# A change to a kernel

A Trainium2 kernel in Tile. Each change is traced through the code before it is run; then its result is given, and at the end why.

## The inputs

From the reference program:

~~~python
D_MODEL = 2048
BATCH = 1
SEQ = 512
DEPTH = 1
CHUNK = 64
EPS = 1e-6
A_HEADS = 8
A_HEAD_DIM = 128
A_WIDTH = A_HEADS * A_HEAD_DIM
B_HEADS = 8
B_HEAD_DIM = 128
B_WIDTH = B_HEADS * B_HEAD_DIM
Q_RANK = 512
KV_RANK = 256
IDX_HEADS = 16
IDX_DIM = 128
TOPK_MAX = 256
Q_BLOCK = 128
REL_BUCKETS = 32
REL_MAX_DIST = 128
SPLIT_SIZES = (A_WIDTH, A_WIDTH, A_WIDTH, A_WIDTH,
               Q_RANK, KV_RANK, IDX_DIM, IDX_HEADS, B_WIDTH,
               D_MODEL, D_MODEL)
SPLIT_POINTS = tuple(sum(SPLIT_SIZES[:i + 1]) for i in range(len(SPLIT_SIZES) - 1))
IN_WIDTH = sum(SPLIT_SIZES)
kernel_name = 'hgrn2_dsa_gated_hybrid_block'
F32 = jnp.float32
_drawn_inputs = setup_inputs
def setup_inputs(seed: int = 0) -> dict:
    key = jax.random.key(seed)
    ks = jax.random.split(key, 20)
    nrm = lambda k, shape, scale: jax.random.normal(k, shape, F32) * scale
    return {
        'x': nrm(ks[0], (BATCH, SEQ, D_MODEL), 1.0),
        'norm_w': 1.0 + nrm(ks[1], (DEPTH, D_MODEL), 0.02),
        'w_in': nrm(ks[2], (DEPTH, D_MODEL, IN_WIDTH), D_MODEL ** -0.5),
        'lb_table': nrm(ks[3], (DEPTH + 1, A_WIDTH), 0.1),
        'gnorm_a': 1.0 + nrm(ks[4], (DEPTH, A_HEAD_DIM), 0.02),
        'q_norm_w': 1.0 + nrm(ks[5], (DEPTH, Q_RANK), 0.02),
        'kv_norm_w': 1.0 + nrm(ks[6], (DEPTH, KV_RANK), 0.02),
        'w_uq': nrm(ks[7], (DEPTH, Q_RANK, B_WIDTH), Q_RANK ** -0.5),
        'w_qidx': nrm(ks[8], (DEPTH, Q_RANK, IDX_HEADS * IDX_DIM), Q_RANK ** -0.5),
        'w_ukv': nrm(ks[9], (DEPTH, KV_RANK, 2 * B_WIDTH), KV_RANK ** -0.5),
        'kidx_norm_w': 1.0 + nrm(ks[10], (DEPTH, IDX_DIM), 0.02),
        'kidx_norm_b': nrm(ks[11], (DEPTH, IDX_DIM), 0.02),
        'w_pa': nrm(ks[12], (DEPTH, A_WIDTH, D_MODEL), A_WIDTH ** -0.5),
        'w_pb': nrm(ks[13], (DEPTH, B_WIDTH, D_MODEL), B_WIDTH ** -0.5),
        'w_out': nrm(ks[14], (DEPTH, D_MODEL, D_MODEL), D_MODEL ** -0.5),
        'rel_bias': nrm(ks[15], (REL_BUCKETS, B_HEADS), 0.5),
        'final_norm_w': 1.0 + nrm(ks[16], (D_MODEL,), 0.02),
    }
def setup_inputs(seed=0):
    import zlib
    import numpy as np
    out = dict(_drawn_inputs(seed))
    spreads = {}
    factors = {'norm_w': 4.827,
     'lb_table': 8.0,
     'gnorm_a': 8.0,
     'q_norm_w': 8.0,
     'kv_norm_w': 8.0,
     'kidx_norm_w': 8.0,
     'kidx_norm_b': 8.0,
     'rel_bias': 3.052,
     'final_norm_w': 2.902}
    for name, (base, spread) in spreads.items():
        noise = np.random.default_rng([zlib.crc32(name.encode()), seed]).standard_normal(out[name].shape)
        drawn = base * np.exp(spread * noise) if base else spread * noise
        out[name] = __import__('jax').numpy.asarray(drawn.astype(out[name].dtype))
    for name, factor in factors.items():
        out[name] = (out[name] * factor).astype(out[name].dtype)
    return out
~~~

## The kernel

This version passes the check below. Parts that the changes do not touch are left out, as marked.

~~~python
import math
from collections import deque
from contextlib import ExitStack
from types import SimpleNamespace
import numpy as np
import concourse.bass as bass
import concourse.tile as tile
from concourse import mybir
from concourse._compat import with_exitstack
import concourse._compat as _compat
START_ORDER = """
        tu00 tu01 sq00 y00 tu02 sq01 y01 tu03 y02 xh00 y03 fh0 xl00 xh01 hh00 fl0 xh03 lh00 fh1 xl01
# ... lines 13 to 31 left out
FR = mybir.dt.float32r
AF = mybir.ActivationFunctionType
OP = mybir.AluOpType
# ... lines 35 to 37 left out
T, D = 512, 2048
NK = D // 128
# ... lines 40 to 44 left out
STILL, MOVED, RANK = 16, 48, 16
# ... lines 46 to 48 left out
def hybrid_block(ctx, tc, x, norm_w, w_in, lb_table, gnorm_a, q_norm_w, kv_norm_w, w_uq,
# ... lines 50 to 52 left out
    V, A, G, PE, SP = nc.vector, nc.scalar, nc.gpsimd, nc.tensor, nc.sync
    x2, out2 = x[0], out[0]
    w_in, w_uq, w_qidx, w_ukv = w_in[0], w_uq[0], w_qidx[0], w_ukv[0]
    w_pa, w_pb, w_out = w_pa[0], w_pb[0], w_out[0]
    const = ctx.enter_context(tc.tile_pool(name="const", bufs=1))
    wpool = ctx.enter_context(tc.tile_pool(name="weights", bufs=3))
    xpool = ctx.enter_context(tc.tile_pool(name="xt", bufs=1))
    mmp = ctx.enter_context(tc.tile_pool(name="mmp", bufs=4, space=PSUM))
    sdp = ctx.enter_context(tc.tile_pool(name="sdp", bufs=4, space=PSUM))
    dram = ctx.enter_context(tc.tile_pool(name="scratch", bufs=1, space=DRAM))
# ... lines 63 to 65 left out
    def split(hi, lo, src):
        A.activation(hi, src, AF.Copy)
        V.tensor_tensor(lo, src, hi.bitcast(F32), op=OP.subtract)
    def mm3(ps, lh, ll, rh, rl, first, last):
        PE.matmul(ps, lh, rh, start=first, stop=False, skip_group_check=True)
        PE.matmul(ps, lh, rl, start=False, stop=False, skip_group_check=True)
        PE.matmul(ps, ll, rh, start=False, stop=last, skip_group_check=True)
    def mm(ps, l, r, first, last):
        PE.matmul(ps, l, r, start=first, stop=last, skip_group_check=True)
# ... lines 75 to 84 left out
    c_qw, c_kvw, c_iw, c_ib, c_gw = cols[:, 16:20], cols[:, 20:22], cols[:, 22:23], cols[:, 23:24], cols[:, 24:25]
# ... lines 86 to 92 left out
    cq_d = dram.tile([4, 128, T], F32, name="cq_d")
# ... lines 94 to 97 left out
    def enter(name, side=None, space=None):
        cm = tc.tile_pool(name=name, bufs=1, side=side, reuse_waits="tile")
# ... lines 100 to 103 left out
    R = SimpleNamespace(load=0.0, chunk=0)
# ... lines 105 to 107 left out
    def load(i):
        parts, kc, n = specs[i][:3]
        t = wpool.tile([128, WCAP], F32, name="wr", bufs=2)
        v = t[:, :kc * n].rearrange("p (k n) -> p k n", k=kc)
        for lo, hi, src in parts:
            SP.dma_start(v[:, :, lo:hi], src.rearrange("(k p) n -> p k n", p=128))
        raws[i] = t
    def load_ahead():
        while issued[0] < min(issued[1] + 2, len(specs)):
            load(issued[0])
# ... lines 118 to 120 left out
    def pair_sums(t, at):
        b = t.rearrange("p (q n) -> p q n", q=4)
        sv = R.g.tile([128, 4, 256], F32, name="sv", bufs=R.sv)
        vh, vl = (a.rearrange("p (q n) -> p q n", q=4) for a in weight_places(at))
        V.tensor_tensor(sv[:, 0:2, :], b[:, 1:3, :], b[:, 0:1, :].to_broadcast([128, 2, 256]), op=OP.add)
        V.tensor_tensor(sv[:, 2, :], sv[:, 1, :], b[:, 1, :], op=OP.add)
        V.tensor_tensor(sv[:, 3, :], sv[:, 2, :], b[:, 3, :], op=OP.add)
        bh = R.g.tile([128, 3, 256], FR, name="bh", bufs=3)
        bl = R.g.tile([128, 3, 256], FR, name="bl", bufs=3)
        A.activation(bh, b[:, 1:4, :], AF.Copy)
        for i in (0, 2):
            A.activation(vh[:, i:i + 2, :], sv[:, i:i + 2, :], AF.Copy)
        V.tensor_tensor(bl, b[:, 1:4, :], bh.bitcast(F32), op=OP.subtract)
        V.tensor_tensor(vl, sv, vh.bitcast(F32), op=OP.subtract)
        return bh, bl, vh, vl
    def prep(i):
        while issued[1] < min(i + 3, len(specs)):
# ... lines 138 to 143 left out
            _, kc, n = specs[j][:3]
# ... lines 145 to 149 left out
            hi, lo = weight_places(*specs[j][3:] or (0,))
            split(hi[:, :kc * n], lo[:, :kc * n], t[:, :kc * n])
            halves[j] = tuple(a[:, :kc * n].rearrange("p (k n) -> p k n", k=kc) for a in (hi, lo))
            issued[1] += 1
    def high_parts(i):
# ... lines 155 to 159 left out
        _, kc, n = specs[j][:3]
        t = raws.pop(j)[:, :kc * n]
        hi, lo = (a[:, :kc * n] for a in weight_places(*specs[j][3:] or (0,)))
        A.activation(hi, t, AF.Copy)
        def low_parts():
            V.tensor_tensor(lo, t, hi.bitcast(F32), op=OP.subtract)
            halves[j] = tuple(a.rearrange("p (k n) -> p k n", k=kc) for a in (hi, lo))
# ... lines 167 to 184 left out
    def drain(name):
        lane = lanes[name]
        while lane:
            for _ in lane[0]:
# ... lines 189 to 191 left out
    def feat_job(src, col, ntile, nk, kc, rhs, evac, before=None, width=T, after=None, place=0,
                 often=False, late_lows=False):
        at = len(specs)
        n = ntile * 128
        for k in range(0, nk, kc):
            specs.append(([(0, n, src[k * 128:(k + kc) * 128, col:col + n])], kc, n, place))
        def run():
            if before:
                before()
            ps = [mmp.tile([128, T], F32, name="acc")[:, 0:width] for _ in range(ntile)]
            for i in range(nk // kc):
                low_parts = high_parts(at + i) if late_lows else prep(at + i)
                wh, wl = halves.pop(at + i)
                for c in range(ntile):
                    for k in range(kc):
                        kk = i * kc + k
                        rh, rl = rhs(kk)
                        s = slice(c * 128, c * 128 + 128)
                        mm3(ps[c], wh[:, k, s], wl[:, k, s], rh, rl, kk == 0, kk == nk - 1)
                        if often and k == 1:
                            pump()
                    if kk == nk - 1 and not late_lows:
                        evac(c, ps[c])
                    if ntile < 4 or c % 2:
                        pump()
                    if kk == nk - 1 and late_lows:
                        evac(c, ps[c])
                    if low_parts and not c:
                        low_parts()
                if after and i in after:
                    after[i]()
        jobs.append(run)
# ... lines 224 to 227 left out
    def x_rhs(k):
        return xh[k // 4][:, k % 4, :], xl[k // 4][:, k % 4, :]
    def start():
        R.v0 = enter("v0")
        R.x = enter("sums")
# ... lines 233 to 240 left out
        R.ys = [R.x.tile([128, 2048], F32, name=f"y{g}", tag=f"s{4 + g}").rearrange(
            "p (t j n) -> p t j n", t=4, j=4) for g in range(4)]
# ... lines 243 to 250 left out
        raw = [None] * 4
# ... lines 252 to 255 left out
        def load_w(i):
            raw[i] = p0.tile([128, 4, 272], F32, name=f"fr{i}")
            for o, c0, c1 in ((0, 2048, 2304), (256, 4992, 5008)):
                SP.dma_start(raw[i][:, :, o:o + c1 - c0],
                             w_in[i * 512:(i + 1) * 512, c0:c1].rearrange("(k p) n -> p k n", p=128))
# ... lines 261 to 271 left out
        def keep_busy(n):
            for _ in range(n):
# ... lines 274 to 288 left out
        def sq_(t, i):
            A.activation(sq, xs[t][i], AF.Square, accum_out=factor(t, i))
# ... lines 291 to 296 left out
        def sc(t, i):
            if t == 2:
                V.tensor_scalar(xs[t][i], xs[t][i], factor(t, 3), None, op0=OP.mult)
            else:
                A.activation(xs[t][i], xs[t][i], AF.Copy, scale=factor(t, 3))
# ... lines 302 to 309 left out
        def y(t, g):
            V.tensor_tensor(y_of(t, g), pts[t, g].rearrange("p (j t) -> p j t", j=4),
                            wc[:, g * 4:g * 4 + 4, None].to_broadcast([128, 4, 128]), op=OP.mult)
        def high(t, g):
            A.activation(xh[g][:, :, tokens(t)], y_of(t, g), AF.Copy)
        def low(t, g):
            V.tensor_tensor(xl[g][:, :, tokens(t)], y_of(t, g), xh[g][:, :, tokens(t)].bitcast(F32), op=OP.subtract)
        def fh(g):
            A.activation(wh[g], raw[g], AF.Copy)
        def fl(g):
            V.tensor_tensor(wl[g], raw[g], wh[g].bitcast(F32), op=OP.subtract)
# ... lines 321 to 326 left out
        def take_v(t):
            A.activation(v[:, t, :], accs[t][:, 0:256], AF.Copy, scale=factor(t, 3) if t < 2 else 1.0)
        def take_widx(t):
            if t < 2:
                V.tensor_scalar(widx[:, t, :], accs[t][:, 256:272], factor(t, 3), None, op0=OP.mult)
            else:
                V.tensor_copy(widx[:, t, :], accs[t][:, 256:272])
        def dg(t):
            spreads[t] = diag, p0.tile([128, 128], F32, name=f"rrow{t}", tag=("rrow", "nw")[t]), None
            V.tensor_scalar(spreads[t][0], ident, factor(t, 3), None, op0=OP.mult)
# ... lines 337 to 341 left out
        def sy(t, g):
            V.tensor_tensor(y_of(t, g), y_of(t, g), spreads[t][1][:, None, :].to_broadcast([128, 4, 128]), op=OP.mult)
        split_weights = {}
        def weights_high(i):
            t = raws.pop(i)
            _, kc, n = specs[i][:3]
            split_weights[i] = t[:, :kc * n], *(a[:, :kc * n] for a in weight_places(*specs[i][3:]))
            A.activation(split_weights[i][1], split_weights[i][0], AF.Copy)
        def weights_low(i):
            t, hi, lo = split_weights[i]
            V.tensor_tensor(lo, t, hi.bitcast(F32), op=OP.subtract)
            halves[i] = tuple(a.rearrange("p (k n) -> p k n", k=specs[i][1]) for a in (hi, lo))
# ... lines 354 to 368 left out
        for word in START_ORDER.split():
# ... lines 370 to 375 left out
    def open_branches():
        R.v = enter("values")
        R.s = enter("shared")
        R.q = enter("idx", side="right")
        R.M = R.s.tile([128, 1280], F32, name="M")
        R.ckh = R.s.tile([128, 2, T], FR, name="ckh")
        R.ckl = R.s.tile([128, 2, T], FR, name="ckl")
        R.ident = R.s.tile([128, 128], F32, name="ident")
        R.levels = R.s.tile([128, 6, 32], U8, name="levels")
# ... lines 385 to 388 left out
        R.i = enter("norms")
        R.ckv = R.i.tile([128, 2, T], F32, name="ckv")
        for p in (3, 2):
            for n in "fkq":
                hg[p, n] = place(p, [128, 2, T], F32, "h" + n, "h" + n)
        lanes["hgrn"].append(early_gen())
    def t5_gen():
# ... lines 396 to 401 left out
        SP.dma_start(rb[0:32], rel_bias)
        raw = R.i.tile([128, 384], F32, name="nt", bufs=2)
        SP.dma_start(raw, c_buckets)
        yield
        yield
        A.activation(oh, raw, AF.Copy)
        split(*rbs, rb)
        yield
        ps = bank("t5")
        for i, r in enumerate(rbs):
            mm(ps[:H, :384], r, oh, i == 0, i == 1)
        V.tensor_copy(far, ps[:H, 0:1])
        V.tensor_scalar(tl, ps[:H, :384], far, None, op0=OP.subtract)
        late[1].append(lambda: SP.dma_start(t5_d, tl))
        for _ in range(4):
            yield
        for h in range(0, H, 2):
            SP.dma_start(bh_d[:, h * 384:h * 384 + 768],
                         bass.AP(tensor=t5_d.tensor, offset=t5_d.offset + h * 384, ap=[[0, 128], [1, 768]]))
            yield
    def lb_gen():
        mx = R.i.tile([128, H], F32, name="mx")
        V.tensor_tensor(mx, cols[:, 0:8], cols[:, 8:16], op=OP.max)
        V.tensor_sub(lb, cols[:, 0:8], mx)
        V.tensor_sub(oml, cols[:, 8:16], mx)
        A.activation(lb, lb, AF.Exp)
        A.activation(oml, oml, AF.Exp)
        V.tensor_add(oml, lb, oml)
        V.reciprocal(oml, oml)
        V.tensor_tensor(lb, lb, oml, op=OP.mult)
        V.tensor_scalar(oml, lb, -1.0, 1.0, op0=OP.mult, op1=OP.add)
        yield
    def kx_evac(c, ps):
        t = R.i.tile([128, T], F32, name="kx")
        A.activation(t, ps, AF.Copy)
        late[1].append(lambda: SP.dma_start(kx_d, t))
    def ckv_evac(c, ps):
        t = R.i.tile([128, T], F32, name=f"ck{c}")
        A.activation(t, ps, AF.Copy)
        late[1].append(lambda: SP.dma_start(ckv_d[c], t))
    def rstd_row(ps, width, r=None):
        r = R.i.tile([128, T], F32, name="rr") if r is None else r
        A.activation(r, ps, AF.Ln, bias=eps, scale=1.0 / width)
        A.activation(r, r, AF.Exp, scale=-0.5)
        return r
    def chunk(*ks):
# ... lines 448 to 480 stand in the diff
        SP.dma_start(t, kx_d)
        yield
        yield from chunk(2)
        split(*parts, t)
        yield
        ps = row_sums(*parts)
        yield
# ... lines 488 to 494 stand in the diff
        ps = row_sums(*parts)
        yield
        yield from chunk(0)
        A.activation(ps, ps, AF.Ln, bias=eps, scale=1.0 / 128)
        A.activation(ps, ps, AF.Exp, scale=-0.5)
        yield from chunk(1)
        V.scalar_tensor_tensor(t, t, c_iw, ps, op0=OP.mult, op1=OP.mult)
        V.tensor_scalar(t, t, c_ib, None, op0=OP.add)
        yield from chunk(2)
# ... lines 504 to 516 stand in the diff
        for j in range(n):
            ss.append(R.i.tile([128, T], F32, name="nsq", bufs=2))
            A.activation(ss[j], raw[:, j, :], AF.Square)
            if j:
                V.tensor_add(ss[j], ss[j - 1], ss[j])
        yield
        sh = R.i.tile([128, T], FR, name="sumh")
        sl = R.i.tile([128, T], FR, name="suml")
        split(sh, sl, ss[-1])
        yield
        yield
        ps = bank("ns")
        mm(ps, ones_r, sh, True, False)
        mm(ps, ones_r, sl, False, True)
        r = rstd_row(ps, n * 128)
        yield
        for j in range(n):
            t = R.i.tile([128, T], F32, name="nt", bufs=2)
            V.scalar_tensor_tensor(t, raw[:, j, :], w[:, j:j + 1], r, op0=OP.mult, op1=OP.mult)
            A.activation(hi[:, j, :], t, AF.Copy)
            yield
            V.tensor_tensor(lo[:, j, :], t, hi[:, j, :].bitcast(F32), op=OP.subtract)
            yield
    IDX_SCALE = 16 ** -0.5 * 128 ** -0.5
    waiting = []
    def qidx_evac(h0):
        def evac(c, ps):
            qh = R.q.tile([128, 384], FR, name="qih", bufs=3)
            ql = R.q.tile([128, 384], FR, name="qil", bufs=3)
            split(qh, ql, ps)
            if len(waiting) > 1:
                lanes["misc"].append(waiting.pop(0))
            waiting.append(idx_gen(h0 + c, qh, ql))
        return evac
    def idx_gen(h, qh, ql):
        place = {b: bank("sc")[:, 0:b * 128 + 128] for b in (3, 2, 1)}
        for b in (3, 2, 1):
            s = slice(b * 128 - 128, b * 128)
            n = slice(0, b * 128 + 128)
            mm3(place[b], qh[:, s], ql[:, s], R.kih[:, n], R.kil[:, n], True, True)
        r = R.q.tile([128, 1280], F32, name="relu", bufs=2)
        for b in (3, 2, 1):
            m = slice(MO[b], MO[b] + b * 128 + 128)
            A.activation(r[:, m], place[b], AF.Relu, scale=IDX_SCALE)
        for b in (3, 2, 1):
            m = slice(MO[b], MO[b] + b * 128 + 128)
            w = widx[:, b, h:h + 1]
            if h == 0:
                V.tensor_scalar(R.M[:, m], r[:, m], w, None, op0=OP.mult)
            else:
                V.scalar_tensor_tensor(R.M[:, m], r[:, m], w, R.M[:, m], op0=OP.mult, op1=OP.add)
        yield
    def top_gen():
# ... lines 570 to 573 left out
        for b in (1, 2, 3):
            m = R.M[:, MO[b]:MO[b] + b * 128 + 128]
            for i in range(16):
                while credit <= 0:
                    yield
                    credit += 2.9 - R.load - 0.3 * bool(lanes["norm"])
                credit -= 0.4 + 0.27 * (b + 1)
                m8 = R.s.tile([128, 8], F32, name="m8", bufs=2)
                V.max(m8, m)
                V.match_replace(m, m8, m, GONE)
                if i == 15:
                    V.tensor_scalar(m, m, -2e38, NEG, op0=OP.is_gt, op1=OP.mult)
    def place(p, shape, dtype, name, tag):
        if p == 1 or tag not in ("hf", "hk", "hq"):
            return R.h.tile(shape, dtype, name=name, tag=tag)
        return R.i.tile(shape, dtype, name=name, tag=f"{tag}{p or 3}")
    def ai_job(p, early=False):
        at = len(specs)
        c0 = 2048 + p * 256
        for k in range(0, NK, 4):
            specs.append(([(0, 256, w_in[k * 128:(k + 4) * 128, c0:c0 + 256])], 4, 256, MOVED))
        def run():
            ps = [mmp.tile([128, T], F32, name="acc") for _ in range(2)]
            for i in range(4):
                low_parts = (prep if early else high_parts)(at + i)
                wh, wl = halves.pop(at + i)
                for k in range(4):
                    kk = i * 4 + k
                    rh, rl = x_rhs(kk)
                    for t in range(4):
                        s = slice(t * 128, t * 128 + 128)
                        mm3(ps[t // 2][:, (t % 2) * 256:(t % 2) * 256 + 256], rh[:, s], rl[:, s],
                            wh[:, k, :], wl[:, k, :], kk == 0 and t % 2 == 0, kk == NK - 1)
# ... lines 607 to 610 left out
            if early:
                for i in range(2):
                    t = R.g.tile([128, 2, 256], F32, name=f"c{i}")
                    A.activation(t, ps[i].rearrange("p (t n) -> p t n", t=2), AF.Copy)
                    SP.dma_start(v_d[:, 2 * i:2 * i + 2, :], t)
                return
            v = hg[p, "v"] = R.v.tile([128, 4, 256], F32, name="hv", bufs=2)
            for i in range(2):
                A.activation(v[:, 2 * i:2 * i + 2, :], ps[i].rearrange("p (t n) -> p t n", t=2), AF.Copy)
        jobs.append(run)
    def af_evac(p):
        def evac(c, ps):
            if c == 0:
                hg[p, "f"] = place(p, [128, 2, T], F32, "hf", "hf")
                hg[p, "k"] = place(p, [128, 2, T], F32, "hk", "hk")
            A.activation(hg[p, "f"][:, c, :], ps, AF.Sigmoid)
            forget(p, c)
        return evac
    def forget(p, c):
        f, k, h = hg[p, "f"][:, c, :], hg[p, "k"][:, c, :], 2 * p + c
        A.activation(f, f, AF.Identity, bias=lb[:, h:h + 1], scale=oml[:, h:h + 1])
        A.activation(k, f, AF.Copy, bias=1.0, scale=-1.0)
    def early_gen():
        for p in (3, 2):
            yield
            for i, n in ((1, "f"), (0, "q")):
                SP.dma_start(hg[p, n], qf_d[i, 2 * p - 4:2 * p - 2].rearrange("f p t -> p f t"))
            yield
        SP.dma_start(R.ckv, ckv_d.rearrange("f p t -> p f t"))
        for _ in range(2):
            yield
        for p in (3, 2):
            forget(p, 0)
            yield
            forget(p, 1)
            yield
            A.activation(hg[p, "q"], hg[p, "q"], AF.Copy, scale=128 ** -0.5)
            yield
    def aq_evac(p):
        def evac(c, ps):
            if c == 0:
                hg[p, "q"] = place(p, [128, 2, T], F32, "hq", "hq")
            q = hg[p, "q"][:, c, :]
            A.activation(q, ps, AF.Sigmoid)
            V.scalar_tensor_tensor(q, ps, 128 ** -0.5, q, op0=OP.mult, op1=OP.mult)
            if c == 1:
                lanes["hgrn"].append(hgrn_gen(p))
        return evac
    def hgrn_gen(p):
        f, k, q = (hg[p, n] for n in "fkq")
        near = R.h.tile([128, 8, 32], F32, name="hnear")
        G.memset(near, 0.0)
        if p == 1:
# ... lines 664 to 671 stand in the diff
            if l == 0:
                return a
            names = "p n"[:len(a.shape) * 2 - 3]
            return a.rearrange(f"{names} (b a m) -> {names} b a m", a=2, m=1 << (l - 1))[..., 1, :]
        def scores(l, ps, qf, kf):
            m = 1 << l >> 1
            if l < 6:
                w = 16 if l else 32
                for n in range(8):
                    for h in range(0, 128, 32):
                        s = n * 128 + h
                        mm(ps[h:h + 32, n * w:n * w + w], kf[:, s:s + 32], late_half(qf[:, s:s + 32], l), True, True)
                return
            for n in range(0, 8, 2):
                for h in range(0, 128, 2 * m):
                    for i in range(0, m, 32):
                        for odd in (0, 1):
                            s = (n + odd) * 128 + h
                            o = h + odd * m + i
                            j = s // 2 if l == 6 else s + i
                            mm(ps[o:o + 32, n // 2 * m:n // 2 * m + m], kf[:, j:j + 32],
                               qf[:, s + m:s + 2 * m], True, True)
        def decay(l):
            if l == 0:
                V.tensor_tensor(qs, qf, tot, op=OP.mult)
                return
            m = 1 << (l - 1)
            nb = 1024 // (2 * m)
            qv = qf.rearrange("p (n a m) -> p n a m", a=2, m=m)
            kv = kf.rearrange("p (n a m) -> p n a m", a=2, m=m)
            tv = tot.rearrange("p (n a) -> p n a", a=2)
            qo = qv
            if l == 1:
                qo = qs.rearrange("p (n a m) -> p n a m", a=2, m=m)
                A.activation(qv[:, :, 0, :], qo[:, :, 0, :], AF.Copy)
            V.tensor_tensor(qv[:, :, 1, :], qo[:, :, 1, :],
                            tv[:, :, 0:1].to_broadcast([128, nb, m]), op=OP.mult)
            V.tensor_tensor(kv[:, :, 0, :], kv[:, :, 0, :],
                            tv[:, :, 1:2].to_broadcast([128, nb, m]), op=OP.mult)
        def total(l):
            return total_of(tot, l) if l else tot
        def total_of(tot, l):
            nb = 512 >> (l - 1)
            tv = tot.rearrange("p (n a) -> p n a", a=2)
            nt = R.h.tile([128, nb], F32, name=f"tot{l}", tag=f"tot{l % 2}")
            V.tensor_tensor(nt, tv[:, :, 0], tv[:, :, 1], op=OP.mult)
            return nt
        def keep(l):
            half = 1 << (l - 1)
            qv, kv, qo = (a.rearrange("p (n a m) -> p n a m", a=2, m=half) for a in (qf, kf, qs))
            A.activation(qo[:, :, 1, :], qv[:, :, 1, :], AF.Copy)
            if l == 2:
                out = R.h.tile([128, 1024], F32, name="hks", tag="hS")
                A.activation(out, kf, AF.Copy)
                return out
            if l == 4:
                A.activation(ks.rearrange("p (n a m) -> p n a m", a=2, m=half)[:, :, 0, :],
                             kv[:, :, 0, :], AF.Copy)
                return ks
            out = R.h.tile([128, 512], F32, name="hks", tag="hkd")
            A.activation(out.rearrange("p (n m) -> p n m", m=half), kv[:, :, 0, :], AF.Copy)
            return out
        for l in range(8):
            R.load = (1.2, 2.7, 1.2, 2.7, 1.2, 2.7, 2.4, 1.8)[l]
            if l % 2 == 0:
# ... lines 737 to 739 left out
                if l == 6:
                    S = R.h.tile([128, 8, 128], F32, name="hS")
                    A.activation(S, zero[:, :, None].to_broadcast([128, 8, 128]), AF.Copy)
# ... lines 743 to 760 left out
            else:
                pairs = S.rearrange("p (n a) t -> p n a t", a=2)
                for i in range(2):
                    m = 32 << i
                    for h in range(0, 128, 2 * m):
                        for odd in (0, 1):
                            o = h + odd * m
                            A.activation(pairs[h:h + m, :, odd, h + m:h + 2 * m],
                                         ps[o:o + m, at[i]:at[i] + 4 * m].rearrange("p (n t) -> p n t", n=4),
                                         AF.Copy)
            yield
        tot = after
        R.load = 0.0
        kd = R.h.tile([128, 2, 3, 128], F32, name="hkd")
        for c in range(2):
# ... lines 776 to 778 left out
            A.activation(kd[:, c], pt[:, :384].rearrange("p (j t) -> p j t", j=3), AF.Copy)
        for h in range(0, 128, 32):
            A.activation(S[h:h + 32, :, h:h + 32], near[h:h + 32], AF.Copy)
# ... lines 782 to 786 left out
        R.load = 1.4
        v = hg[p, "v"]
        st = R.h.tile([128, 2, 3, 128], F32, name="hst")
        for c in range(2):
# ... lines 791 to 794 left out
            A.activation(st[:, c, 0, :], pp[:, 0:128], AF.Copy)
            for j in (1, 2):
                V.scalar_tensor_tensor(st[:, c, j, :], st[:, c, j - 1, :],
                                       tot[:, c * 4 + j:c * 4 + j + 1],
                                       pp[:, j * 128:(j + 1) * 128], op0=OP.mult, op1=OP.add)
        yield
        sq = place(p, [128, 2, T], F32, "hk", "hk")
        zs = []
        o = place(p, [128, 2, T], F32, "ho", "hf")
        for c in range(2):
# ... lines 805 to 810 left out
            A.activation(o[:, c], po, AF.Copy)
            A.activation(sq[:, c], po, AF.Square)
            R.load = 0.5 + 0.7 * c
            yield
            zs.append((place(p, [128, T], FR, "hzh", ("hkd", "hst")[c]),
                       place(p, [128, T], FR, "hzl", ("hq", "hS")[c])))
            split(*zs[c], sq[:, c])
        R.load = 0.7
        yield
        R.load = 0.0
# ... lines 821 to 825 left out
        A.activation(sq, sq, AF.Exp, scale=-0.5)
        yield
        R.load = 2.9
        for c in range(2):
            r = sq[:, c]
            V.scalar_tensor_tensor(r, o[:, c], c_gw, r, op0=OP.mult, op1=OP.mult)
            V.tensor_tensor(r, r, gate[:, c], op=OP.mult)
        yield
        R.load = 2.4
        for c in range(2):
            y = [place(p, [128, T], FR, f"hy{i}", (("hkd", "hst"), ("hq", "hf"))[i][c]) for i in range(2)]
            split(*y, sq[:, c])
# ... lines 838 to 840 left out
        R.load = 0.6
    at_ = {}
    def uq_evac(p):
        def evac(c, ps):
            if c == 0:
                at_[p, "q"] = [R.a.tile([128, 2, T], FR, name=f"aq{i}") for i in range(2)]
            hi, lo = (a[:, c, :] for a in at_[p, "q"])
            A.activation(hi, ps, AF.Copy, scale=128 ** -0.5)
            V.scalar_tensor_tensor(lo, ps, 128 ** -0.5, hi.bitcast(F32), op0=OP.mult, op1=OP.subtract)
        return evac
    def ukv_job(p):
        at = len(specs)
        specs.append(([(0, 512, w_ukv[0:256, p * 512:(p + 1) * 512])], 2, 512))
        def run():
            drain("att")
            prep(at)
            wh, wl = halves.pop(at)
            kt = at_[p, "k"] = [R.a.tile([128, 2, T], FR, name=f"ak{i}") for i in range(2)]
            v = at_[p, "v"] = [R.a.tile([128, 4, 256], FR, name=f"av{i}") for i in range(2)]
            for c in range(2):
                ps = mmp.tile([128, T], F32, name="acc")
                s = slice(c * 256, c * 256 + 128)
                for k in range(2):
                    mm3(ps, wh[:, k, s], wl[:, k, s], R.ckh[:, k, :], R.ckl[:, k, :], k == 0, k == 1)
                split(kt[0][:, c, :], kt[1][:, c, :], ps)
            pump()
            for t2 in range(2):
                ps = mmp.tile([128, T], F32, name="acc")
                for k in range(2):
                    for t in range(2):
                        s = slice((t2 * 2 + t) * 128, (t2 * 2 + t + 1) * 128)
                        r = [w[:, k, :].rearrange("p (c a d) -> p c a d", c=2, a=2)[:, :, 1, :]
                             for w in (wh, wl)]
                        o = ps[:, t * 256:(t + 1) * 256].rearrange("p (c d) -> p c d", c=2)
                        mm3(o, R.ckh[:, k, s], R.ckl[:, k, s], r[0], r[1], k == 0 and t == 0, k == 1)
                split(*(a[:, t2 * 2:t2 * 2 + 2, :] for a in v), ps.rearrange("p (t n) -> p t n", t=2))
            lanes["att"].append(att_gen(p))
            pump()
        jobs.append(run)
    def att_bias(h):
        bh = R.a.tile([128, 256], F32, name="bh")
        SP.dma_start(bh, bass.AP(tensor=bh_d.tensor, offset=bh_d.offset + h * 384 + 127,
                                 ap=[[H * 384 - 1, 128], [1, 256]]))
        at_[h, "g"] = R.a.tile([128, T], F32, name="ag", bufs=2)
# ... lines 885 to 893 left out
    def att_scores(p, c, MB):
        (qh, ql), (kh, kl) = at_[p, "q"], at_[p, "k"]
        bA, bB, bC = bank("lA"), bank("lB"), bank("lC")
        place = {3: bA, 2: bB[:, 0:384], 0: bB[:, 384:512], 1: bC[:, 0:256]}
        for b in (3, 2, 0, 1):
            s, n = slice(b * 128, (b + 1) * 128), slice(0, (b + 1) * 128)
            mm3(place[b], qh[:, c, s], ql[:, c, s], kh[:, c, n], kl[:, c, n], True, True)
        P = R.a.tile([128, 1280], F32, name="P")
        mx = R.a.tile([128, 6], F32, name="mx", bufs=2)
        sm = R.a.tile([128, 4], F32, name="sm", bufs=2)
# ... lines 904 to 906 left out
        for b in (3, 2, 0, 1):
            n, o = (b + 1) * 128, MO[b]
            init = GONE
            if b >= 2:
                init = mx[:, 2 + b:3 + b]
                add_max(P[:, o:o + n - 256], place[b][:, 0:n - 256], R.M[:, o:o + n - 256], GONE, init)
            w = min(n, 256)
            add_max(P[:, o + n - w:o + n], place[b][:, n - w:n], MB[:, b, 256 - w:], init, mx[:, b:b + 1])
        V.tensor_scalar(mx[:, 0:4], mx[:, 0:4], -1.0, None, op0=OP.mult)
# ... lines 916 to 923 left out
        for b in (3, 2, 0, 1):
            V.tensor_scalar(blocks[b], blocks[b], sm[:, b:b + 1], None, op0=OP.mult)
        return blocks
    PT_AT = (0, 512, 1024, 896)
    def att_turn(blocks):
        bk = [bank("tA"), bank("tB"), bank("tC")]
        hi = R.a.tile([128, 1280], FR, name="PT")
# ... lines 931 to 936 left out
        for i, o in enumerate((0, 512, 1024)):
            s = slice(o, min(o + 512, 1280))
            split(hi[:, s], lo[:, s], bk[i][:, 0:s.stop - o])
        return hi, lo
    def att_values(p, c, PT):
# ... lines 942 to 949 left out
        V.tensor_tensor(y, po, y, op=OP.mult)
        if p < 3:
            hl = [R.a.tile([128, T], FR, name=f"ay{i}") for i in range(2)]
            split(*hl, y)
            for i in range(2):
                late[1].append(lambda i=i: SP.dma_start(yb_d[i, h], hl[i].bitcast(F32)))
        else:
            split(*(R.yb[i][1][:, h - 4, :] for i in range(2)), y)
    def att_gen(p):
        def rest(n):
            for _ in range(n + (p > 0)):
# ... lines 961 to 968 left out
        P = yield from att_scores(p, 0, MB)
# ... lines 970 to 974 left out
        yield from rest(1)
        PT = att_turn(P)
        yield from rest(2)
        att_values(p, 0, PT)
        P = yield from att_scores(p, 1, MB)
        yield from rest(3)
        PT = att_turn(P)
        yield from rest(2)
        att_values(p, 1, PT)
        yield
    def open_norms():
        R.c = enter("ranks", side="right")
        R.cqh = R.c.tile([128, 4, T], FR, name="cqh")
        R.cql = R.c.tile([128, 4, T], FR, name="cql")
        R.r = enter("raws", side="right")
        R.kih = R.r.tile([128, T], FR, name="kih")
        R.kil = R.r.tile([128, T], FR, name="kil")
        R.rq = R.r.tile([128, T], F32, name="rq")
        R.i = enter("norms", side="right")
    def open_pairs():
# ... lines 995 to 999 left out
        R.g = enter("pairs")
        R.g.tile([128, STILL], F32, name="gap")
        R.sv, R.at = 2, STILL
# ... lines 1003 to 1013 left out
    def pair_gen():
        for g, y in enumerate(R.ys):
            d = R.i.tile([128, 2, 4, 256], F32, name="sv", bufs=2)
# ... lines 1017 to 1019 left out
            V.tensor_tensor(q[0], a21, a22, op=OP.subtract)
            V.tensor_tensor(q[2], a11, a21, op=OP.subtract)
            V.tensor_tensor(q[1], q[0], a11, op=OP.subtract)
            V.tensor_tensor(q[3], q[1], a12, op=OP.add)
            yield
            for i in range(2):
                hi, hi4, lo, lo4 = sums_place(2 * g + i)
                df = d[:, i].rearrange("p q n -> p (q n)")
                split(hi, lo, df[:, 0:768] if hi4 is not None else df)
                if hi4 is not None:
                    split(hi4, lo4, df[:, 768:])
# ... lines 1031 to 1039 left out
    def pair_specs(src, cols, ks, even=-1):
        for k in ks:
            parts = [(i * 256, i * 256 + 256, src[k * 256:(k + 1) * 256, c:c + 256]) for i, c in enumerate(cols)]
# ... lines 1043 to 1045 left out
    def pair_unit(at, n, rhs, evac, tokens_out=False, ahead={}):
        pools7 = [(mmp, "acc"), (sdp, "sd")] * 3 + [(mmp, "acc")]
        ps = [pool.tile([128, 2, 256], F32, name="pp", tag=tag) for pool, tag in pools7]
        for k in range(n):
# ... lines 1050 to 1058 left out
            if k == n - 1:
                evac(ps)
            R.chunk = k
            pump()
            if k in ahead:
                ahead[k]()
    def pair_job(src, cols, n, rhs, evac):
        at = len(specs)
        pair_specs(src, cols, range(n))
        jobs.append(lambda: pair_unit(at, n, rhs, evac))
    def pair_evac(dst, fn):
        def evac(ps):
            p1, p2, p6, p7, p5, p3, p4 = ps
            c11, c12, c21, c22 = (R.g.tile([128, 2, 256], F32, name=f"c{i}") for i in range(4))
            A.activation(c11, p1, AF.Copy)
            V.tensor_tensor(c12, p6, c11, op=OP.add)
            V.tensor_tensor(c11, p2, c11, op=OP.add)
            V.tensor_tensor(c21, p7, c12, op=OP.add)
            V.tensor_tensor(c12, p5, c12, op=OP.subtract)
            V.tensor_tensor(c22, p5, c21, op=OP.subtract)
            V.tensor_tensor(c12, p3, c12, op=OP.add)
            V.tensor_tensor(c21, p4, c21, op=OP.add)
            for c, f, t in ((c12, 0, 0), (c22, 0, 256), (c11, 1, 0), (c21, 1, 256)):
                def store(c=c, f=f, t=t):
                    if fn[f] is not None:
                        A.activation(c, c, fn[f])
                    late[1].append(lambda: SP.dma_start(dst[f][:, :, t:t + 256].rearrange("f p t -> p f t"), c))
                late[1].append(store)
        return evac
    def gate_pair(j):
        fn = AF.Silu if j < 16 else AF.Sigmoid
        pair_job(w_in, [GATE_COL[j], GATE_COL[j] + 256], NK // 2, x_pair,
                 pair_evac([gate_d[j:j + 2], gate_d[j + 2:j + 4]], [fn, fn]))
    GATE_COL = [3072 + j * 128 for j in range(8)] + [5008 + j * 128 for j in range(8)]
    GATE_COL += [6032 + j * 128 for j in range(32)]
    def gate_job(j0, after):
        def evac(c, ps):
            g = R.u.tile([128, T], F32, name="gs", bufs=4)
            A.activation(g, ps, AF.Sigmoid)
            late[1].append(lambda: SP.dma_start(gate_d[j0 + c], g))
        feat_job(w_in, GATE_COL[j0], 4, NK, 2, x_rhs, evac, after=after)
    jobs.append(lambda: enter("top", side="right").tile([128, 8], F32, name="gap"))
    jobs.append(start)
    jobs.append(open_norms)
    lane = lambda name, gen: jobs.append(lambda: lanes[name].append(gen()))
    c_rhs = lambda k: (R.cqh[:, k, :], R.cql[:, k, :])
# ... lines 1105 to 1111 stand in the diff
        lane("norm", gen)
    for j in range(0, 44, 4):
        for p in (2, 3) if j == 16 else ():
            pair_job(w_in, [p * 256, 1024 + p * 256], NK // 2, x_pair,
                     pair_evac([qf_d[i, 2 * p - 4:2 * p - 2] for i in range(2)], [AF.Silu, AF.Sigmoid]))
        gate_pair(j)
    def close_pairs():
        for _ in range(3):
            flush()
        leave("pairs")
        leave("sums")
    jobs.append(close_pairs)
    jobs.append(open_branches)
    for p in range(8):
        feat_job(w_qidx, p * 256, 2, 4, 4, lambda k: (R.cqh[:, k, 128:], R.cql[:, k, 128:]),
                 qidx_evac(2 * p), width=384)
    def end_index():
        lanes["misc"].extend(waiting)
        drain("misc")
        leave("idx")
        leave("raws")
        R.h = enter("hgrn", side="right")
        lanes["hgrn"].extend((hgrn_gen(3), hgrn_gen(2)))
        lanes["norm"].append(norm_gen(R.ckv, 2, c_kvw, R.ckh, R.ckl))
        lanes["t5"].append(t5_gen())
    def open_att():
        drain("norm")
        drain("t5")
        while len(lanes["hgrn"]) > 1:
            for _ in lanes["hgrn"].popleft():
                pass
        flush()
        flush()
        leave("norms")
# ... lines 1146 to 1160 stand in the diff
    ai_job(3)
# ... lines 1162 to 1171 stand in the diff
                SP.dma_start(y[i][h // 4][:, h % 4:h % 4 + 2, :].bitcast(F32),
                             src[i, h:h + 2].rearrange("h p t -> p h t"))
    R.ya, R.yb = ([[], []] for _ in range(2))
    def take_x(y, g):
        for i, a in enumerate(("xh", "xl")):
            n = 4 if g < 2 else 8
            t = xpool.tile([128, n, T], FR, name=f"y{a[1]}", tag=f"{a}{g}")
            y[i].extend(t[:, j:j + 4, :] for j in range(0, n, 4))
    def end_hgrn():
        drain("hgrn")
        flush()
        flush()
        leave("hgrn")
        R.u = enter("us", side="right")
        load_y(R.ya, ya_d, 2, 4)
    gate_job(44, {1: lambda: (take_x(R.ya, 0), load_y(R.ya, ya_d, 0, 2)),
                  3: lambda: (take_x(R.ya, 1), load_y(R.ya, ya_d, 4, 8)),
                  6: end_hgrn, 7: lambda: take_x(R.yb, 2)})
    def y_rhs(name):
        return lambda k: tuple(y[k // 4][:, k % 4, :] for y in getattr(R, name))
    uqkv(1)
    jobs.append(lambda: load_y(R.yb, yb_d, 0, 2))
    mh, ml, mg = [], [], {}
    def load_gates(i, j0):
        for j in range(i + j0, i + j0 + 2):
            mg[j] = R.u.tile([128, T], F32, name="mg", bufs=6)
            SP.dma_start(mg[j], gate_d[j])
    def pa_evac(j0):
        def evac(c, ps):
            g = mg.pop(16 + j0 + c)
            V.tensor_tensor(g, ps, g, op=OP.mult)
            late[1].append(lambda: SP.dma_start(gate_d[16 + j0 + c], g))
        return evac
    def open_merge():
        drain("att")
        flush()
        flush()
        leave("att")
        leave("shared")
        leave("values")
        leave("us")
        leave("ranks")
        R.m = enter("merged")
        R.s2 = enter("sums2")
        R.u = enter("us")
        R.g = enter("pairs", side="right")
        R.sv, R.at = 1, MOVED
# ... lines 1219 to 1221 left out
    def merge_pair(k, u0, u1):
# ... lines 1223 to 1230 left out
        V.tensor_tensor(d[:, 0, :], a21, a22, op=OP.subtract)
        V.tensor_tensor(d[:, 2, :], a11, a21, op=OP.subtract)
        V.tensor_tensor(d[:, 1, :], d[:, 0, :], a11, op=OP.subtract)
        V.tensor_tensor(d[:, 3, :], d[:, 1, :], a12, op=OP.add)
        A.activation(mh[:, 0, :], a11, AF.Copy)
        A.activation(mh[:, 1:3, :], two, AF.Copy)
        A.activation(last[0], a21, AF.Copy)
        yield
        A.activation(sums[:, 0], d, AF.Copy)
        V.tensor_tensor(ml[:, 0, :], a11, mh[:, 0, :].bitcast(F32), op=OP.subtract)
        V.tensor_tensor(ml[:, 1:3, :], two, mh[:, 1:3, :].bitcast(F32), op=OP.subtract)
        V.tensor_tensor(last[1], a21, last[0].bitcast(F32), op=OP.subtract)
# ... lines 1243 to 1245 left out
        V.tensor_tensor(sums[:, 1], d, sums[:, 0].bitcast(F32), op=OP.subtract)
        ms.append([[b[:, i, :] for i in range(3)] + [sums[:, n, i, :] for i in range(4)]
                   for n, b in enumerate((mh, ml))])
        yield
    def pb_evac(j0):
        us = []
        def evac(c, ps):
            j = j0 + c
            g, u = mg.pop(32 + j), mg.pop(16 + j)
            V.tensor_tensor(g, ps, g, op=OP.mult)
# ... lines 1256 to 1259 left out
        return evac
    jobs.append(lambda: load_gates(16, 0))
    for j in range(0, NK, 2):
        if j + 2 < NK:
            jobs.append(lambda j=j: load_gates(16, j + 2))
        feat_job(w_pa, j * 128, 2, H, 4, y_rhs("ya"), pa_evac(j), often=True)
        if j in (4, 8):
            uqkv(j // 4 + 1)
# ... lines 1268 to 1270 left out
    for j in range(0, NK, 2):
        feat_job(w_pb, j * 128, 2, H, 4, y_rhs("yb"), pb_evac(j))
        if j + 2 < NK:
            jobs.append(lambda j=j: (load_gates(32, j + 2), load_gates(16, j + 2)))
    def out_job():
        at = len(specs)
        HALF = NK // 4
# ... lines 1278 to 1280 left out
        def run():
            two = [xpool.tile([128, 2, D], F32, name=f"o{t}", tag=tag) for t, tag in enumerate(("xh2", "xl2"))]
# ... lines 1283 to 1287 left out
            def block_evac(c0):
                def evac(ps):
# ... lines 1290 to 1297 left out
                    A.activation(c12, p1, AF.Copy)
# ... lines 1299 to 1302 left out
                    V.tensor_tensor(c11, p5, c11, op=OP.subtract)
                    V.tensor_tensor(c21, p5, c22, op=OP.subtract)
# ... lines 1305 to 1309 left out
                return evac
# ... lines 1311 to 1335 left out
            def split_kept(i):
                pool, tag = (xpool, ("xh1", "xl0", "xl1")[i]) if i < 3 else (R.s2, "so4")
                both = pool.tile([128, 2, WCAP], FR, name="wk", tag=tag)
                hi, lo = (both[:, j, :] for j in range(2))
                split(hi, lo, wraw[i])
                kept.append([a.rearrange("p (k n) -> p k n", k=2) for a in (hi, lo)])
            def rest(t):
                o = os[t][:, 0:1536]
                junk = R.o.tile([128, 1536], mybir.dt.bfloat16, name="junk")
                A.activation(junk, o, AF.Square, accum_out=ss[:, t, 0:1])
                A.activation(ss[:, t, 3:4], ss[:, t, 0:1], AF.Identity, bias=eps, scale=1.0 / D)
                V.tensor_tensor(o, o, fw[0][:, 0:1536], op=OP.mult)
# ... lines 1348 to 1363 left out
            def use(w, k, t, half=None):
# ... lines 1365 to 1371 left out
                mm3(acc, *m, w[0][:, k % 2, n], w[1][:, k % 2, n], k == 0, k == NK // 2 - 1)
# ... lines 1373 to 1375 left out
            def residual(t, n, acc, i):
                o = os[t][:, n]
                raw = R.o.tile([128, 512], F32, name="last")[:, 0:n.stop - n.start]
                junk = R.o.tile([128, 512], mybir.dt.bfloat16, name="junk2")[:, 0:n.stop - n.start]
                V.tensor_tensor(raw, acc, o, op=OP.add)
                A.activation(junk, raw, AF.Square, accum_out=ss[:, t, i:i + 1])
# ... lines 1382 to 1385 left out
                V.tensor_tensor(o, raw, fw[:, n], op=OP.mult)
            for t in range(4):
                for half in (None,) if t < 3 else (0, 1):
                    for i, w in enumerate(kept):
# ... lines 1390 to 1398 left out
                for n, on_act in ((slice(768, 1408), False), (slice(0, 384), True), (slice(1408, D), False),
                                  (slice(384, 768), True)):
                    if on_act:
                        A.activation(o[:, n], o[:, n], AF.Copy, scale=rt)
                    else:
                        V.tensor_scalar(o[:, n], o[:, n], rt, None, op0=OP.mult)
# ... lines 1405 to 1430 left out
_INS = ['x', 'norm_w', 'w_in', 'lb_table', 'gnorm_a', 'q_norm_w', 'kv_norm_w', 'w_uq', 'w_qidx',
        'w_ukv', 'kidx_norm_w', 'kidx_norm_b', 'w_pa', 'w_pb', 'w_out', 'rel_bias', 'final_norm_w']
_OUTS = [((1, 512, 2048), 'float32')]
def kernel(**inputs):
    import concourse.bacc as _bacc
    from concourse.bass_utils import run_bass_kernel_spmd as _run
# ... lines 1437 to 1445 left out
    for i, (shape, dtype) in enumerate(_OUTS):
# ... lines 1447 to 1452 left out
~~~

## The check

Each version is built for the chip and then run in the instruction-level simulator with its race detector on. The run must end, and the outputs must be finite and agree with the reference within bounds. A version can fail by a data race, a semaphore race, a deadlock, NaN or inf, wrong values, a read of memory that it has not written, or a refusal by the build. The simulator fills memory that was never written with NaN and refuses most reads of bytes that still belong to an earlier tile. Tile gives a tile its slot at its first write; tiles of one tag take their slots in the order in which the code first writes them, while other ready work may be reordered; a deadlock over slots is found when the kernel is built.

## Change 1, to the kernel above

~~~diff
--- before.py
+++ after.py
@@ -448,33 +448,32 @@
         yield
         while R.chunk not in ks:
             yield
-    def spare(i):
-        return R.g.tile([128, 2, 256], F32, name=f"c{i}").rearrange("p a b -> p (a b)")
+    def spare():
+        return R.g.tile([128, 4, 256], F32, name="sv", bufs=R.sv).rearrange("p (j a) b -> p j (a b)", j=2)
     def row_sums(sh, sl):
         ps = bank("ns")
         mm(ps, ones_r, sh, True, False)
         mm(ps, ones_r, sl, False, True)
         return ps
     def q_squares():
-        raw = [R.cqh[:, j, :].bitcast(F32) for j in range(4)]
+        raw = R.cqh.bitcast(F32)
         for j in range(4):
-            SP.dma_start(raw[j], cq_d[j])
+            SP.dma_start(raw[:, j, :], cq_d[j])
         for j in (0, 2):
             yield from chunk(2 + j // 2)
-            s = [spare(j), spare(j + 1)]
-            for i in range(2):
-                A.activation(s[i], raw[j + i], AF.Square)
+            s = spare()
+            A.activation(s, raw[:, j:j + 2, :], AF.Square)
             if j == 0:
-                V.tensor_add(R.rq, *s)
+                V.tensor_add(R.rq, s[:, 0, :], s[:, 1, :])
             else:
-                V.tensor_add(s[0], *s)
-                V.tensor_add(R.rq, R.rq, s[0])
+                V.tensor_add(s[:, 0, :], s[:, 0, :], s[:, 1, :])
+                V.tensor_add(R.rq, R.rq, s[:, 0, :])
+        yield from chunk(2)
+        split(R.cql[:, 0, :], R.cql[:, 1, :], R.rq)
+        yield
+        ps = row_sums(R.cql[:, 0, :], R.cql[:, 1, :])
+        yield
         yield from chunk(0)
-        split(R.cql[:, 0, :], R.cql[:, 1, :], R.rq)
-        yield
-        ps = row_sums(R.cql[:, 0, :], R.cql[:, 1, :])
-        for _ in range(2):
-            yield
         rstd_row(ps, 512, R.rq)
     def kidx_gen():
         t, parts = R.rq, (R.cqh[:, 2, :], R.cql[:, 2, :])
@@ -488,7 +487,7 @@
         yield from chunk(0)
         V.scalar_tensor_tensor(t, ps, -1.0 / 128, t, op0=OP.mult, op1=OP.add)
         yield from chunk(2)
-        s = spare(3)
+        s = spare()[:, 0, :]
         A.activation(s, t, AF.Square)
         split(*parts, s)
         yield
@@ -504,13 +503,15 @@
         split(R.kih, R.kil, t)
         yield
     def q_rows():
-        for j in range(4):
+        for j in (0, 2):
             yield from chunk(2)
-            t = spare(0)
-            V.scalar_tensor_tensor(t, R.cqh[:, j, :].bitcast(F32), c_qw[:, j:j + 1], R.rq, op0=OP.mult, op1=OP.mult)
-            A.activation(R.cqh[:, j, :], t, AF.Copy)
+            t, hi = spare(), R.cqh[:, j:j + 2, :]
+            for i in range(2):
+                V.scalar_tensor_tensor(t[:, i, :], hi[:, i, :].bitcast(F32), c_qw[:, j + i:j + i + 1], R.rq,
+                                       op0=OP.mult, op1=OP.mult)
+            A.activation(hi, t, AF.Copy)
             yield from chunk(3)
-            V.tensor_tensor(R.cql[:, j, :], t, R.cqh[:, j, :].bitcast(F32), op=OP.subtract)
+            V.tensor_tensor(R.cql[:, j:j + 2, :], t, hi.bitcast(F32), op=OP.subtract)
         yield
     def norm_gen(raw, n, w, hi, lo):
         ss = []
@@ -664,8 +665,6 @@
             hg[p, "v"] = R.v.tile([128, 4, 256], F32, name="hv", bufs=2)
             SP.dma_start(hg[p, "v"], v_d)
         qf, kf, tot = (a.rearrange("p c t -> p (c t)") for a in (q, k, f))
-        R.load = 2.4
-        yield
         qs = R.h.tile([128, 1024], F32, name="hqs", tag="hg")
         ks = kf
         def late_half(a, l):
@@ -1105,7 +1104,7 @@
     lane("misc", lb_gen)
     lane("misc", pair_gen)
     feat_job(w_in, 4608, 2, NK, 4, x_rhs, ckv_evac)
-    feat_job(w_in, 4864, 1, NK, 4, x_rhs, kx_evac)
+    feat_job(w_in, 4864, 1, NK, 8, x_rhs, kx_evac, often=True)
     ai_job(1, early=True)
     pair_job(w_in, [4096, 4352], NK // 2, x_pair, pair_evac([cq_d[0:2], cq_d[2:4]], [None, None]))
     for gen in (kidx_gen, q_squares, q_rows):
@@ -1146,15 +1145,12 @@
         R.a = enter("att")
         for n in ("aq0", "av0", "av1", "ak0", "aq1", "ak1"):
             R.a.tile([128, 2, T] if n[1] != "v" else [128, 4, 256], FR, name=n)
-        for c, ps in enumerate(held):
-            uq_evac(0)(c, ps)
     def af_aq(p):
         feat_job(w_in, 1024 + p * 256, 2, NK, 4, x_rhs, af_evac(p), late_lows=True)
         feat_job(w_in, p * 256, 2, NK, 4, x_rhs, aq_evac(p), late_lows=True)
-    def uq_job(p, evac):
-        feat_job(w_uq, p * 256, 2, 4, 4, c_rhs, evac, place=RANK)
     def uqkv(p):
-        uq_job(p, uq_evac(p))
+        feat_job(w_uq, p * 256, 2, 4, 4, c_rhs, uq_evac(p), place=RANK,
+                 before=None)
         ukv_job(p)
     jobs.append(end_index)
     lane("top", top_gen)
@@ -1162,10 +1158,9 @@
     ai_job(2)
     af_aq(0)
     af_aq(1)
-    held = []
-    uq_job(0, lambda c, ps: held.append(ps))
+    af_aq(1)
     jobs.append(open_att)
-    ukv_job(0)
+    uqkv(0)
     def load_y(y, src, h0, h1):
         for h in range(h0, h1, 2):
             for i in range(2):
~~~

### Trace

1. The diff, hunk by hunk:
   - `spare()` takes tag `sv`, `[128, 4, 256]`, `bufs=R.sv`, viewed as `[128, 2, 512]`, in place of tags `c0` to `c3`.
   - `q_squares` squares two rows per activation, and the split, the row sums and `rstd_row` move to other chunks.
   - `kidx_gen` uses half of a `spare()`.
   - `q_rows` handles two rows per turn.
   - `hgrn_gen` loses `R.load = 2.4` and its first `yield`.
   - The `kx` job uses `kc=8` and `often=True`.
   - `open_att` no longer evacuates `held`; `uqkv` calls `feat_job` directly with `before=None`.
   - The job list gains a second `af_aq(1)`, loses `held` and its `uq_job`, and calls `uqkv(0)` after `open_att`.

2. Does the new `spare()` shape fit its uses? `"p (j a) b -> p j (a b)"` with j=2 turns 4x256 into 2x512. `raw[:, j:j + 2, :]` is `[128, 2, 512]`, and `s[:, 0, :]` is 512 wide like `R.rq`. `R.cqh.bitcast(F32)` keeps 4x512. `pair_sums` makes the tag `sv` in the same shape with the same `bufs=R.sv`, so no slot grows.

3. Could sharing `sv` (two slots, `R.sv = 2`) tie a knot? In `q_squares`, s is written and last read without a yield: no tile is held over. In `q_rows`, t is written at chunk 2 and last read at chunk 3 by `V.tensor_tensor(R.cql[:, j:j + 2, :], t, ...)`. Between them one unit step traces one further weight pair in steady state, so one other `sv` tile takes the second slot; the tile after that comes with or after the subtraction. The lines inside `prep` and `pair_unit` that fix this count are left out, so this stays as a small doubt.

4. Is `R.cql` safe as scratch? `split(R.cql[:, 0, :], R.cql[:, 1, :], R.rq)` precedes `row_sums` on the same slices, and `q_rows` overwrites them later. The norm lane holds kidx, squares and rows in sequence, and Tile's dependencies order the matmul reads before the overwrite. `row_sums` holds one `ns` bank across into a following chunk 0; `pair_unit` takes three `sd` tiles, and `sdp` has four. That closes.

5. The `kx` job: kc 8 times n 128 gives 1024 elements, as does kc 4 times n 256 in the `ckv` job above it, so the weight slot holds it. `nk // kc` is 2 and kk runs 0 to 15; `start` falls at kk 0 and `last` at 15. `often` only adds a `pump()` at k == 1. Fine.

6. `uqkv(0)` after `open_att`: the tiles `aq0`, `aq1` are made in `uq_evac` at c == 0 in `R.a`, which `open_att` has entered. `c_rhs` reads `R.cqh` and `R.cql`; pool `ranks` stays until `open_merge`. Nothing still reads `held`.

7. The removed yield in `hgrn_gen`: only a pump position and a pacing number. The memset of `near` and the `v_d` load keep their data dependencies.

8. Now the doubled line. The unchanged context already has `af_aq(1)`, and `+    af_aq(1)` follows it. So four `feat_job`s run for p=1. At c == 0 each `af_evac(1)` makes new `hf` and `hk` tiles, and each `aq_evac(1)` a new `hq` tile. Since p == 1, `place` returns `R.h.tile(..., tag=tag)`, and `enter` makes the pool with `bufs=1`: one slot per tag. At c == 1 each `aq_evac(1)` executes `lanes["hgrn"].append(hgrn_gen(p))`, so two generators for p=1 stand in the lane, called g1 and g2.

9. Which tiles do g1 and g2 see? `f, k, q = (hg[p, n] for n in "fkq")` is evaluated at a generator's first step. g1 enters the lane behind `hgrn_gen(0)`, itself appended only at the end of `af_aq(0)`. If g1 starts after the second `af_aq(1)`, both take the second tiles, hf#2, hk#2, hq#2.

10. In that case g1 runs first. It ends its matrix part with `sq = place(p, [128, 2, T], F32, "hk", "hk")`, a third tile in the single slot `hk`. Its first write, `A.activation(sq[:, c], po, AF.Square)`, needs hk#2 released, and the release waits for every accessor of hk#2, g2's included. g2 reads hk#2 as `kf`; at l == 2 `keep` does `out = R.h.tile([128, 1024], F32, name="hks", tag="hS")` and `A.activation(out, kf, AF.Copy)`.

11. Can g2's copy go ahead early? Its output needs the one slot of tag `hS`, and tiles of a tag are first written in code order. g1 put later tiles there: `place(p, [128, T], FR, "hzl", ("hq", "hS")[c])` for c=1, written by `split(*zs[c], sq[:, c])`, which reads sq. So sq waits for hk#2's release, that waits for g2's copy, that waits for slot `hS` after g1's `hzl`, and `hzl` waits for sq. The circle is closed, whatever the engine order.

12. Suppose g1 starts before the second jobs' evacuations. Then it holds hf#1 or hq#1, and the new tile of that tag is first written in the middle of its work. The new tile waits for g1's later reads, while g1's own later tiles in those tags (`ho` in `hf`, `sq` in `hk`, `hzh`/`hzl` and `hy` in `hkd`, `hq`) come after the new tile in tag order. The accumulator banks of the waiting evacuation also block later TensorE work. That is another hold-up of the same kind.

13. Could g1 be complete before the second `af_evac`? The second `af` job has four weight steps with a pump for each of two c's, eight pumps; g1 alone yields once in each of eight levels and several times afterwards, with `hgrn_gen(0)` ahead of it. The body of `pump` is left out, but such a finish looks out of reach. `open_att`'s loop `while len(lanes["hgrn"]) > 1` comes after both jobs and does not help.

14. Weighing: the `sv` sharing is at most a doubt. The repeated `af_aq(1)` is met on every schedule: a second generator for p=1 uses tiles whose slots the first generator needs, and the slot allocation should find the circle while building, before any value is computed. Had it run, g2 would have used q and k already decayed in place, but that lies behind the deadlock.

Verdict before the run: it deadlocks (chance of passing: 4 in 100).

### Result

The version deadlocked.

~~~text
DeadlockException: Deadlock detected!
Tile ho_11350 (needed by I-11359, InstActivation from kernel.py::810) is waiting for a slot of tag 'hf' of pool 'hgrn' (bufs=1); all of that tag's slots are held by hf_11202.
Tile wr_11422 (needed by I-11423, InstDMACopy from kernel.py::113) is waiting for a slot of tag 'wr' (without tag= or offset=, a tile's tag is its name) of pool 'weights' (bufs=2); all of that tag's slots are held by wr_11317, wr_11374.
If the tiles on a line above must be live at the same time, raise bufs= for their tag or give some of them another tag.
  line 1444, in kernel: with tile.TileContext(nc) as tc:
~~~

## Trying a fix

Steps 8 to 10 found it: the added `af_aq(1)` doubles the p=1 work. At line 810 `ho_11350` waits for the one `hf` slot, held by `hf_11202`, likely the second job's tile, still owed g2's reads; `wr_11422` at line 113 stalls behind. The repair runs p=1 once.

~~~diff
--- before.py
+++ after.py
@@ -1159,5 +1159,4 @@
     af_aq(0)
     af_aq(1)
-    af_aq(1)
     jobs.append(open_att)
     uqkv(0)
~~~

With one `af_aq(1)`, one generator for p=1 is appended, so `ho` follows the only `hf` tile of pool `hgrn` and waits only for reads traced before it. `uqkv(0)` still runs after `open_att`, as the change intends. Left to fear is a fault behind this one: the `spare()` tiles sharing the two `sv` slots, or the moved chunk timing resting on left-out lines. Both looked sound in steps 3 and 4, so passing is likely. Chance of passing: 88 in 100.

The patched version passed the check.

The pass confirms that the doubled `af_aq(1)` was the fault; the patched version was not run on a chip. The patch cures it and gives up only the repeated job. "Steps 8 to 10 found it" is too wide: step 8 found the doubled job, while steps 9 and 10 follow a branch that the ids make unlikely. "Both looked sound in steps 3 and 4" is wrong: step 3 ends "this stays as a small doubt". "`wr_11422` at line 113 stalls behind" is a guess resting on left-out lines. No hunk was tested alone.

## Why change 1 failed

The deciding rule is the check's: slots are given at first write, and tiles of one tag are first written in code order; `bufs=1` comes from the code. The second generator's `V.tensor_tensor(qs, qf, tot, op=OP.mult)` reads the second `hf` and needs the second `hq`, which likely waits behind the first generator's `hzl`. That `hzl` is split from `sq`, which in tag `hk` follows the second `hk` and so waits for the second generator too. Before the change, one generator for p=1 left no reader behind its own `ho`.

On a chip. The build stops while the instructions are being ordered, so no program exists and nothing reaches a chip.

The trace in hindsight. The verdict before the run was right. Step 8 decided it, and step 12's branch, `ho` "in `hf`" coming after the new tile, is the one the message fits.

Step 12's "The new tile waits for g1's later reads" misses for `hf`: the new tile likely holds the slot already. Its tag order misses too: in `hq` the first generator's `hzl` likely comes before the new tile, and the doubled jobs put no new tile in `hkd`.

Steps 9 to 11 follow the other branch, where both generators share the second tiles. The ids make it unlikely: the holder and `ho` are 148 apart, while `scores` has 32 matmuls at each of levels 0 to 5, 192 in all, so the first generator had likely started on the earlier `hf`. Step 14's "g2 would have used q and k already decayed in place" fits only that branch.

Step 3 left a doubt on `sv`, and step 13 rested on the left-out `pump`. The patched version keeps the `sv` sharing, so that doubt is settled for the check.

To carry over. When a job that fills tags with few slots and queues a generator is listed twice, check whether the first generator's later tiles in those tags wait behind tiles that only the second generator releases.
